# A change to a kernel

A Trainium2 kernel in Tile. Each change is traced through the code before it is run; then its result is given, and at the end why.

## The inputs

From the reference program:

~~~python
D_MODEL = 2048
BATCH = 1
SEQ = 512
DEPTH = 1
CHUNK = 64
PLE_DIM = 256
DN_HEADS = 16
DN_HEAD_DIM = 128
DN_WIDTH = DN_HEADS * DN_HEAD_DIM
SHORT_CONV = 4
CONV_CH = D_MODEL
CONV_KERNEL = 31
N_BRANCHES = 2
EPS = 1e-6
IN_SIZES = (3 * DN_WIDTH,
            DN_WIDTH,
            DN_HEADS,
            DN_HEADS,
            2 * CONV_CH,
            CONV_CH,
            N_BRANCHES * D_MODEL)
IN_COLS = sum(IN_SIZES)
kernel_name = "hybrid_gdn_conformer_streaming_block"
_drawn_inputs = setup_inputs
def setup_inputs(seed: int = 0) -> dict:
    key = jax.random.key(seed)
    ks = jax.random.split(key, 24)
    f32 = jnp.float32
    nrm = lambda k, shape, s: jax.random.normal(k, shape, f32) * s
    gain = lambda k, shape: 1.0 + 0.05 * jax.random.normal(k, shape, f32)
    dt = jnp.exp(jax.random.uniform(ks[7], (DEPTH, DN_HEADS), f32, np.log(1e-3), np.log(1e-1)))
    return {
        "x": nrm(ks[0], (BATCH, SEQ, D_MODEL), 1.0),
        "p": nrm(ks[1], (DEPTH, BATCH, SEQ, PLE_DIM), 1.0),
        "g_pre": gain(ks[2], (DEPTH, D_MODEL)),
        "w_in": nrm(ks[3], (DEPTH, D_MODEL, IN_COLS), D_MODEL ** -0.5),
        "b_gate": nrm(ks[4], (DEPTH, N_BRANCHES * D_MODEL), 0.02),
        "w_conv_qkv": nrm(ks[5], (DEPTH, SHORT_CONV, 3 * DN_WIDTH), SHORT_CONV ** -0.5),
        "a_log": jnp.log(jax.random.uniform(ks[6], (DEPTH, DN_HEADS), f32, 1.0, 16.0)),
        "dt_bias": dt + jnp.log(-jnp.expm1(-dt)),
        "g_dn_out": gain(ks[8], (DEPTH, DN_HEAD_DIM)),
        "w_dw": nrm(ks[9], (DEPTH, CONV_KERNEL, CONV_CH), CONV_KERNEL ** -0.5),
        "b_dw": nrm(ks[10], (DEPTH, CONV_CH), 0.02),
        "ln_g": gain(ks[11], (DEPTH, CONV_CH)),
        "ln_b": nrm(ks[12], (DEPTH, CONV_CH), 0.02),
        "w_br_a": nrm(ks[13], (DEPTH, DN_WIDTH, D_MODEL), DN_WIDTH ** -0.5),
        "w_br_b": nrm(ks[14], (DEPTH, CONV_CH, D_MODEL), CONV_CH ** -0.5),
        "w_out": nrm(ks[15], (DEPTH, D_MODEL, D_MODEL), D_MODEL ** -0.5),
        "g_post": gain(ks[16], (DEPTH, D_MODEL)),
        "w_ple_gate": nrm(ks[17], (DEPTH, D_MODEL, D_MODEL), D_MODEL ** -0.5),
        "w_ple_proj": nrm(ks[18], (DEPTH, PLE_DIM, D_MODEL), PLE_DIM ** -0.5),
        "g_ple": gain(ks[19], (DEPTH, D_MODEL)),
    }
def setup_inputs(seed=0):
    import zlib
    import numpy as np
    out = dict(_drawn_inputs(seed))
    spreads = {}
    factors = {'b_gate': 8.0, 'b_dw': 4.292, 'ln_g': 3.024, 'ln_b': 8.0}
    for name, (base, spread) in spreads.items():
        noise = np.random.default_rng([zlib.crc32(name.encode()), seed]).standard_normal(out[name].shape)
        drawn = base * np.exp(spread * noise) if base else spread * noise
        out[name] = __import__('jax').numpy.asarray(drawn.astype(out[name].dtype))
    for name, factor in factors.items():
        out[name] = (out[name] * factor).astype(out[name].dtype)
    return out
~~~

## The kernel

This version passes the check below. Parts that the changes do not touch are left out, as marked.

~~~python
from collections import deque
from contextlib import ExitStack
import numpy as np
import concourse.bass as bass
import concourse.tile as tile
from concourse import mybir
F32 = mybir.dt.float32
F32R = mybir.dt.float32r
AF = mybir.ActivationFunctionType
ALU = mybir.AluOpType
AX = mybir.AxisListType.X
P = 128
T = 512
NTT = T // P
D = 2048
NK = D // P
NH = 16
CHUNK = 64
EPS = 1e-6
PLE = 256
TAPS = 31
LOP = 23
HP = 4
CP = 6
QKV_TILES = 48
Z_TILE0 = 48
BA_TILE = 64
# ... lines 28 to 30 left out
V_GPRE = 0
V_CONV = V_GPRE + NK
V_DW = V_CONV + QKV_TILES * 4
V_BG = V_DW + NK * TAPS
V_BDW = V_BG + 32
V_LNG = V_BDW + NK
V_LNB = V_LNG + NK
V_GDN = V_LNB + NK
V_ALOG = V_GDN + 1
V_DT = V_ALOG + NH
V_COLS = V_DT + NH
C_ID = 0
C_SWAP = 128
C_CUM = 256
C_BLK = 384
C_HALF0 = 512
C_HALF1 = 640
C_ONES = 768
C_TRI = 896
C_VI = 960
C_COLS = 1216
# ... lines 52 to 70 left out
def _body(ctx, tc, A, out):
    nc = tc.nc
    PSUM = bass.MemoryType.PSUM
    mm = nc.tensor.matmul
    const = ctx.enter_context(tc.tile_pool(name="const", bufs=1, side="right"))
    rawp = ctx.enter_context(tc.tile_pool(name="rawp", bufs=3, side="right"))
    ring = ctx.enter_context(tc.tile_pool(name="ring", bufs=4))
    hpool = ctx.enter_context(tc.tile_pool(name="hpool", bufs=32))
    slots = ctx.enter_context(tc.tile_pool(name="slots", bufs=21, side="right"))
    small = ctx.enter_context(tc.tile_pool(name="small", bufs=2, side="right"))
    dram = ctx.enter_context(tc.tile_pool(name="dram", bufs=1, space=bass.MemoryType.DRAM))
    cst = const.tile([P, C_COLS], F32, name="cst")
    vec = const.tile([P, V_COLS], F32, name="vec")
    nc.sync.dma_start(cst[:, 0:P], A["consts"][:, 0:P])
    ident = cst[:, C_ID:C_ID + P]
    half_c = const.tile([P, 8], F32, name="half_c")
    nc.gpsimd.memset(half_c, 0.5)
    mhalf_c = const.tile([P, 8], F32, name="mhalf_c")
    nc.gpsimd.memset(mhalf_c, -0.5)
    pin = tc.keep_in_program_order
    def cc(col, n=P):
        return cst[:, col:col + n]
    def vv(col, n=1):
        return vec[:, col:col + n]
    prep_src = deque()
    prepped = deque()
    def prep():
        if not prep_src:
            return
        src = prep_src.popleft()
        raw = rawp.tile([P, 1024], F32, tag="raw", name="raw", bufs=3)
        nc.sync.dma_start(raw, src)
        for q in range(2):
            rq = raw[:, q * T:(q + 1) * T]
            w = ring.tile([P, 1024], F32R, tag="w", name="w")
# ... lines 106 to 109 left out
    def next_piece():
        while len(prepped) < 3 and prep_src:
            prep()
        return prepped.popleft()
    jobs = deque()
    active = []
    def spawn(gen, period, key=None):
        active.append([gen, period, period, key])
    def tick():
        for a in list(active):
            a[2] -= 1
            if a[2] <= 0:
                steps = next(a[0], "end")
                if steps == "end":
                    active.remove(a)
                else:
                    a[2] = steps or a[1]
    def finish(key=None):
        while any(key is None or a[3] == key for a in active):
            for a in list(active):
                if (key is None or a[3] == key) and next(a[0], "end") == "end":
                    active.remove(a)
    def run_jobs():
        while jobs:
            jobs.popleft()()
    gps_ctx = ExitStack()
    gps = gps_ctx.enter_context(tc.tile_pool(name="gps", bufs=2, space=PSUM, side="right"))
    def w_in_tile(t):
        return A["w_in"][t]
    def gemm_cm(src, rhs, evac):
        if src is not None:
            prep_src.extend([src[0], src[1]])
        def job():
            ps = gps.tile([P, T], F32, tag="g", name="g")
            for qt in range(4):
                hi, lo = next_piece()
                for kk in range(4):
                    k = qt * 4 + kk
                    rh, rl = rhs[k]
                    wh = hi[:, kk * P:(kk + 1) * P]
                    wl = lo[:, kk * P:(kk + 1) * P]
                    mm(ps, wh, rh, start=(k == 0), stop=False)
                    tick()
                    mm(ps, wh, rl, start=False, stop=False)
                    tick()
                    mm(ps, wl, rh, start=False, stop=(k == NK - 1))
                    tick()
            evac(ps)
        jobs.append(job)
    hT = []
    pe_dram = dram.tile([4, NTT, P, T], F32, name="pe_dram")
    def embed_in():
        pT = []
        for k in range(2):
            pr = slots.tile([P, T], F32, tag="s", name="pr")
            nc.sync.dma_start(pr, A["pT"][k])
            ph = slots.tile([P, T], F32R, tag="s", name="ph")
            nc.scalar.copy(ph, pr)
            pl = slots.tile([P, T], F32R, tag="s", name="pl")
            nc.vector.tensor_tensor(pl, pr, ph.bitcast(F32), ALU.subtract)
            pT.append((ph, pl))
        return pT
    def embed(j, pT, xps):
        ps = [xps.tile([P, T], F32, tag="xp", name="e_ps") for _ in range(NTT)]
# ... lines 174 to 181 left out
        for tt in range(NTT):
            e = slots.tile([P, T], F32, tag="s", name="e_sb")
# ... lines 184 to 186 left out
    def load_x():
        with tc.tile_pool(name="xin", bufs=1) as xin, tc.tile_pool(name="xps", bufs=6, space=PSUM) as xps:
            xs = []
            H = D // 2
# ... lines 191 to 194 left out
            for tt in range(NTT):
                xt = xin.tile([P, D], F32, name=f"x{tt}")
# ... lines 197 to 202 left out
                ss = small.tile([P, 2], F32, tag="xss", name="xss")
                junk = xin.tile([P, H], F32, name="xjunk")
                for hf in range(2):
                    nc.scalar.activation(junk, xt[:, hf * H:(hf + 1) * H], AF.Square, accum_out=ss[:, hf:hf + 1])
                ms = small.tile([P, 1], F32, tag="xms", name="xms")
                nc.vector.tensor_tensor(ms, ss[:, 0:1], ss[:, 1:2], ALU.add)
                nc.vector.tensor_scalar(ms, ms, 1.0 / D, EPS, ALU.mult, ALU.add)
                rs = small.tile([P, 1], F32, tag="xrs", name="xrs")
# ... lines 211 to 218 left out
            for k in range(NK):
                ps = xps.tile([P, T], F32, tag="xp", name="xp")
                for tt in range(NTT):
                    nc.tensor.transpose(ps[:, tt * P:(tt + 1) * P], xs[tt][:, k * P:(k + 1) * P], ident)
                hh = hpool.tile([P, T], F32R, tag="h", name="hh")
                hl = hpool.tile([P, T], F32R, tag="h", name="hl")
# ... lines 225 to 231 left out
    hd = heads_ctx.enter_context(tc.tile_pool(name="hd", bufs=2))
    wps = heads_ctx.enter_context(tc.tile_pool(name="wps", bufs=2, space=PSUM))
    sps = heads_ctx.enter_context(tc.tile_pool(name="sps", bufs=4, space=PSUM))
    hp1 = heads_ctx.enter_context(tc.tile_pool(name="hp1", bufs=1))
    TH = [P, NTT, NH]
    beta = hp1.tile(TH, F32, name="beta")
    neg_eg = hp1.tile(TH, F32, name="neg_eg")
    eg_sw = hp1.tile(TH, F32, name="eg_sw")
    ek = hp1.tile(TH, F32, name="ek")
    eS = hp1.tile([P, 2, NTT, NH], F32, name="eS")
    e_dram = dram.tile([NH // 2, P, 512], F32, name="e_dram")
    u_dram = dram.tile([NK, P, T], F32, name="u_dram")
    Tc = hp1.tile([P, 8, 64], F32, name="Tc")
    nc.gpsimd.memset(Tc, 0.0)
    VP = hp1.tile([P, 8, 2, 64], F32, name="VP")
    nc.gpsimd.memset(VP, 0.0)
    Xz = [[hp1.tile([P, P], F32, name=f"Xz{i}{par}") for par in range(2)] for i in range(2)]
    vz = [[hp1.tile([P, P], F32, name=f"vz{i}{par}") for par in range(2)] for i in range(2)]
# ... lines 250 to 253 left out
    def beta_decay(ps):
        sb = hd.tile([32, T], F32, tag="cv", name="ba_cm")
        nc.scalar.copy(sb, ps[0:32, :])
        yield
        pt = wps.tile([P, T], F32, tag="w", name="ba_t")
# ... lines 259 to 264 left out
        scratch = [slots.tile([P, 8, n], F32, tag="s", name="ba_s") for _ in range(2)]
        taken = [0]
        def tl(nm):
            taken[0] += 1
            return scratch[(taken[0] - 1) // 8][:, (taken[0] - 1) % 8, :]
# ... lines 270 to 276 left out
        ea = hp1.tile([P, NH], F32, name="ea")
# ... lines 278 to 298 left out
        g = hp1.tile(TH, F32, name="g_log")
# ... lines 300 to 303 left out
        pc = wps.tile([P, T], F32, tag="w", name="gc_ps")
# ... lines 305 to 309 left out
        gc = hp1.tile(TH, F32, name="gc")
# ... lines 311 to 321 left out
        pw = wps.tile([P, T], F32, tag="w", name="sw_ps")
        mm(pw[:, 0:n], cc(C_SWAP), eg, start=True, stop=True)
        nc.vector.tensor_copy(eg_sw.rearrange("p t h -> p (t h)"), pw[:, 0:n])
        blk = hp1.tile([P, P], F32R, name="blk")
        nc.vector.tensor_copy(blk, cc(C_BLK))
        gh = hp1.tile(TH, F32R, name="gh")
        nc.vector.tensor_copy(gh, g)
        gl = hp1.tile(TH, F32R, name="gl")
        nc.vector.tensor_tensor(gl, g, gh.bitcast(F32), ALU.subtract)
        tri = cst[:, C_TRI:C_TRI + 64].unsqueeze(1).unsqueeze(1).broadcast_to([P, 2, NTT, 64])
        for gi in range(NH // 2):
            tg = []
            for eng, src, tag in ((nc.vector, gh, "ke"), (nc.gpsimd, gl, "vh")):
                t = hd.tile([P, 2, NTT, 64], F32R, tag=tag, name="tg", bufs=2)
# ... lines 336 to 340 left out
            pr = wps.tile([P, T], F32, tag="w", name="r_ps")
# ... lines 342 to 344 left out
            ed = hd.tile([P, 2, NTT, 64], F32, tag="W", name="E_mk", bufs=1)
# ... lines 346 to 356 left out
    def conv4(ps, ct):
        y = hd.tile([P, T], F32, tag="cv", name="cv")
        w0 = V_CONV + ct * 4
        nc.scalar.activation(y, ps, AF.Copy, scale=vv(w0 + 3))
        for s in range(1, 4):
            nc.vector.scalar_tensor_tensor(y[:, s:], ps[:, 0:T - s], vv(w0 + 3 - s), y[:, s:], ALU.mult, ALU.add)
        return y
    hstate = [dict() for _ in range(NH)]
    def evac_k(h):
        def f(ps):
            y = conv4(ps, 16 + h)
            kc = hd.tile([P, T], F32, tag="kc", name="kc", bufs=2)
            nc.scalar.activation(kc, y, AF.Silu)
            kq = hd.tile([P, NTT, 4, 64], F32, tag="kq", name="kq", bufs=4)
            nc.gpsimd.tensor_copy(kq[:, :, 0::3, :], kc.rearrange("p (t x i) -> p t x i", x=2, i=64))
            hstate[h].update(kc=kc, kq=kq)
        return f
    def evac_q(h):
        def f(ps):
            y = conv4(ps, h)
            nc.scalar.activation(hstate[h]["kq"][:, :, 1:3, :], y.rearrange("p (t x i) -> p t x i", x=2, i=64), AF.Silu)
        return f
    def evac_v(h):
        def f(ps):
            y = conv4(ps, 32 + h)
            vc = hd.tile([P, T], F32, tag="vc", name="vc", bufs=2)
            nc.scalar.activation(vc, y, AF.Silu)
            hstate[h].update(vc=vc)
        return f
    def evac_z(h):
        def f(ps):
            z = hd.tile([P, T], F32, tag="za", name="za", bufs=3)
            nc.scalar.activation(z, ps, AF.Silu)
            hstate[h].update(z=z)
        return f
    def head_scan(g, hh, G):
# ... lines 393 to 396 left out
        O = hd.tile([P, NTT, P], F32, tag="O", name="O", bufs=2)
        S = None
        for c in range(8):
# ... lines 400 to 405 left out
            else:
                pa = sps.tile([P, P], F32, tag="s", name="psA")
# ... lines 408 to 412 left out
            pb = sps.tile([P, P], F32, tag="s", name="psB")
            mm(pb, VP[:, x, :, :].rearrange("p x i -> p (x i)"), X, start=True, stop=True)
            yield
            if c < 7:
                nc.scalar.activation(vt[a:a + 64, :], pb[a:a + 64, :], AF.Copy, scale=c_all[a:a + 64, x:x + 1])
                yield 2
                pS = sps.tile([P, P], F32, tag="s", name="psS")
                mm(pS, ke[:, tt, :], vt, start=True, stop=True)
                S2 = hd.tile([P, P], F32, tag="S", name="S", bufs=4)
# ... lines 422 to 425 left out
                S = S2
# ... lines 427 to 431 left out
        ms = hd.tile([P, NTT], F32, tag="ms", name="ms")
        junk = hd.tile([P, P], F32, tag="junk", name="junk", bufs=1)
# ... lines 434 to 436 left out
        rs = hd.tile([P, NTT], F32, tag="ors", name="ors")
        nc.vector.scalar_tensor_tensor(rs, ms, 1.0 / P, G["epsq"][:, hh * NTT:(hh + 1) * NTT], ALU.mult, ALU.add)
        rs2 = hd.tile([P, NTT], F32, tag="ors2", name="ors2")
# ... lines 440 to 446 left out
        po = wps.tile([P, NTT, 2, 64], F32, tag="w", name="po")
# ... lines 448 to 452 left out
        oa = slots.tile([P, T], F32, tag="s", name="oa")
# ... lines 454 to 458 left out
    def group(g):
        G = dict(ke=[], vh=[])
        E = hd.tile([P, 2, NTT, 64], F32, tag="E", name="E", bufs=1)
        nc.sync.dma_start(E.rearrange("p h t i -> p (h t i)"), e_dram[g])
        sk = hd.tile([P, 8], F32, tag="sk", name="sk")
        sq = hd.tile([P, 8], F32, tag="sq", name="sq")
        nk = hd.tile([P, 8], F32, tag="nk", name="nk")
        c_all = hd.tile([P, 8], F32, tag="c_all", name="c_all")
        W = hd.tile([P, 8, 2, 64], F32, tag="W", name="W", bufs=1)
        Ec = E.rearrange("p h t i -> p (h t) i")
        junk = hd.tile([P, P], F32, tag="junk", name="junk", bufs=1)
# ... lines 470 to 473 left out
        for hh, h, s4, kq, kc, vc in heads:
            pk = wps.tile([P, NTT, P], F32, tag="w", name="pk")
# ... lines 476 to 480 left out
            ke = hd.tile([P, NTT, P], F32, tag="ke", name="ke", bufs=2)
# ... lines 482 to 485 left out
            rk = hd.tile([P, NTT], F32, tag="rk", name="rk")
            nc.vector.reciprocal(rk, sk[:, s4])
            nc.vector.tensor_tensor(c_all[:, s4], rk, beta[:, :, h], ALU.mult)
            nc.gpsimd.tensor_tensor(Ec[:, s4, :], E[:, hh], c_all[:, s4].unsqueeze(2).broadcast_to([P, NTT, 64]), ALU.mult)
        for hh, h, s4, kq, kc, vc in heads:
            yield
            pq = wps.tile([P, NTT, P], F32, tag="w", name="pq")
# ... lines 493 to 497 left out
        for hh, h, s4, kq, kc, vc in heads:
            pv = wps.tile([P, NTT, P], F32, tag="w", name="pv")
# ... lines 500 to 502 left out
            vh = hd.tile([P, NTT, P], F32, tag="vh", name="vh", bufs=2)
            nc.vector.tensor_tensor(vh, pv, nk[:, s4].unsqueeze(2).broadcast_to([P, NTT, P]), ALU.mult)
            G["vh"].append(vh)
        yield
        pgs = []
        for hh, h, s4, kq, kc, vc in heads:
            pg = wps.tile([P, NTT, 2, 64], F32, tag="w", name="pg")
            for c in range(8):
                tt, par = divmod(c, 2)
                a = 64 * par
                pair = kq[:, tt, 0:2, :] if par == 0 else kq[:, tt, 3:1:-1, :]
                mm(pg[a:a + 64, tt, :, :], kq[:, tt, 3 * par, :], pair, start=True, stop=True)
            pgs.append(pg)
        yield 6
        for hh, h, s4, kq, kc, vc in heads:
            nc.vector.scalar_tensor_tensor(W[:, s4, 0, :], pgs[hh][:, :, 0, :], -1.0, Ec[:, s4, :], ALU.mult, ALU.mult)
            nc.vector.tensor_tensor(W[:, s4, 1, :], pgs[hh][:, :, 1, :], Ec[:, s4, :], ALU.mult)
        pe = wps.tile([P, T], F32, tag="w", name="pe")
        mm(pe[:, 0:8], cc(C_SWAP), sq, start=True, stop=True)
        epsq = hd.tile([P, 8], F32, tag="epsq", name="epsq")
        nc.vector.tensor_scalar(epsq, pe[:, 0:8], EPS, EPS * P, ALU.add, ALU.mult)
        G.update(epsq=epsq, c=c_all)
        U = W[:, :, 0, :]
        QK = W[:, :, 1, :]
        Ud = hd.tile([P, 32, 4, 8], F32, tag="Ud", name="Ud", bufs=1)
        for qd in range(4):
            r = slice(32 * qd, 32 * qd + 32)
            b = 32 * (qd % 2)
            nc.scalar.copy(Ud[r], U[r, :, b:b + 32].rearrange("p x s -> p s x").unsqueeze(2).broadcast_to([32, 32, 4, 8]))
        yield
        VT = hd.tile([P, 32, 8], F32, tag="VT", name="VT", bufs=1)
        nc.gpsimd.tensor_copy(VT.rearrange("p j i -> p (j i)"), cc(C_VI, 256))
        UT = hd.tile([P, 32, 32], F32, tag="UT", name="UT", bufs=1)
        UTf = UT.rearrange("p m j -> p (m j)")
# ... lines 537 to 539 left out
        prod = hd.tile([P, 256], F32, tag="prod", name="prod", bufs=1)
# ... lines 541 to 554 left out
        Vd = hd.tile([P, 8, 4, 8], F32, tag="Vd", name="Vd", bufs=1)
        nc.vector.transpose(Vd.rearrange("p i r x -> p (i r x)"), VT.rearrange("p j i -> p i j"))
        yield
        for qd in (0, 2, 1, 3):
            r = slice(32 * qd, 32 * qd + 32)
            b, par = 32 * (qd % 2), qd // 2
            dst = VP[r, :, par, b:b + 32]
# ... lines 562 to 564 left out
        pz = wps.tile([P, 8, 64], F32, tag="w", name="pz")
        py = wps.tile([P, 8, 32], F32, tag="w", name="py")
        for x in range(8):
            for a in (0, 64):
                mm(py[a + 32:a + 64, x, :], U[a:a + 32, x, 32:64], Tc[a:a + 32, x, 0:32], start=True, stop=True)
        for x in range(8):
            for a in (0, 64):
                mm(pz[a:a + 64, x, :], Tc[a:a + 64, x, :], QK[a:a + 64, x, :], start=True, stop=True)
        yield 6
        Y = hd.tile([P, 8, 32], F32, tag="Y", name="Y", bufs=1)
        for a in (0, 64):
            nc.scalar.copy(Y[a + 32:a + 64], py[a + 32:a + 64])
        for par in range(2):
            r = slice(64 * par, 64 * par + 64)
            nc.scalar.copy(VP[r, :, 1 - par, :], pz[r])
        yield 8
        pd = wps.tile([P, 8, 2, 32], F32, tag="w", name="pd")
        for x in range(8):
            for a in (0, 64):
                mm(pd[a:a + 32, x], Y[a + 32:a + 64, x, :], VP[a + 32:a + 64, x, :, 32:64], start=True, stop=True)
        yield 6
        for par in range(2):
            r = slice(64 * par, 64 * par + 32)
            nc.scalar.copy(VP[r, :, par, 32:64], pd[r, :, par, :])
            v = VP[r, :, 1 - par, 32:64]
            nc.vector.tensor_tensor(v, v, pd[r, :, 1 - par, :], ALU.add)
        yield
        scans = [head_scan(g, hh, G) for hh in range(2)]
        while scans:
            wait = None
            for s in list(scans):
                got = next(s, "end")
                if got == "end":
                    scans.remove(s)
                else:
                    wait = got
            yield wait
    for g in range(NH // 2):
        pair = (2 * g, 2 * g + 1)
        for h in pair:
            gemm_cm(w_in_tile(16 + h), hT, evac_k(h))
            gemm_cm(w_in_tile(h), hT, evac_q(h))
            gemm_cm(w_in_tile(32 + h), hT, evac_v(h))
        jobs.append(lambda g=g: spawn(group(g), HP, "heads"))
        for h in pair:
            gemm_cm(w_in_tile(Z_TILE0 + h), hT, evac_z(h))
    u_t = [None] * NK
    done = [0]
    acc = []
    sg_t = {}
    cpool = [slots, "s"]
    def evac_glu_b(i):
        def f(ps):
            sg = cpool[0].tile([P, T], F32, tag=cpool[1], name="sg")
            nc.scalar.activation(sg, ps, AF.Sigmoid)
            sg_t[i] = sg
        return f
    def dwconv(i, u):
        w0 = V_DW + i * TAPS
        y = cpool[0].tile([P, T], F32, tag=cpool[1], name="uc")
# ... lines 625 to 629 left out
        if i == 0:
            acc.append(slots.tile([P, T], F32, tag="s", name="acc"))
            nc.gpsimd.tensor_copy(acc[0], y)
        else:
            nc.gpsimd.tensor_tensor(acc[0], acc[0], y, ALU.add)
        nc.sync.dma_start(u_dram[i], y)
        done[0] += 1
    def evac_glu_a(i):
        def f(ps):
            u = sg_t.pop(i)
            nc.vector.tensor_tensor(u, ps, u, ALU.mult)
            spawn(dwconv(i, u), CP)
        return f
    def glu_pair(i):
        gemm_cm(w_in_tile(GLU_TILE0 + 16 + i), hT, evac_glu_b(i))
        gemm_cm(w_in_tile(GLU_TILE0 + i), hT, evac_glu_a(i))
    mixed = [None] * NK
    gate_b = [None] * NK
    def evac_gate(dst, i, col, pool=None):
        def f(ps):
            gt = (pool or slots).tile([P, T], F32, tag="s2" if pool else "s", name="gt")
            nc.scalar.activation(gt, ps, AF.Sigmoid, bias=vv(V_BG + col))
            dst[i] = gt
        return f
    def gate_a(i):
        gemm_cm(w_in_tile(GATE_TILE0 + i), hT, evac_gate(mixed, i, i))
# ... lines 656 to 662 left out
    lop = s2_ctx.enter_context(tc.tile_pool(name="lop", bufs=LOP))
    s2 = s2_ctx.enter_context(tc.tile_pool(name="s2", bufs=40 - LOP))
    cpool[:] = [s2, "s2"]
    def low(n, name, dt=F32R):
        return lop.tile([P, T], dt, tag="lop", name=name) if n < LOP else s2.tile([P, T], dt, tag="s2", name=name)
    oT = []
    def split_oa():
        for h in range(NH):
            oh = low(2 * h, "oh")
            nc.scalar.copy(oh, o_a[h])
            ol = low(2 * h + 1, "ol")
            nc.vector.tensor_tensor(ol, o_a[h], oh.bitcast(F32), ALU.subtract)
            oT.append((oh, ol))
            yield
    spawn(split_oa(), 7, "oa")
    def evac_ya(i):
        def f(ps):
            nc.vector.tensor_tensor(mixed[i], ps, mixed[i], ALU.mult)
        return f
    gate_a(4)
    glu_pair(1)
    jobs.append(lambda: finish("oa"))
    nglu = 2
    for i in range(NK):
        gemm_cm(A["w_br_a"][i], oT, evac_ya(i))
        if i + 5 < NK:
# ... lines 689 to 695 left out
    def layer_norm():
        while done[0] < NK:
            yield
        for i in range(NK):
            u_t[i] = s2.tile([P, T], F32, tag="s2", name="ur")
            nc.sync.dma_start(u_t[i], u_dram[i])
            yield
        pm = lps.tile([P, T], F32, tag="l", name="mean_ps")
        mm(pm, ones, acc[0], start=True, stop=True)
        mean = low(0, "mean", F32)
        nc.vector.tensor_scalar(mean, pm, 1.0 / D, None, ALU.mult)
        acc2 = low(0, "acc2", F32)
        for i in range(NK):
            u = u_t[i]
            (nc.gpsimd if i % 3 == 2 else nc.vector).tensor_tensor(u, u, mean, ALU.subtract)
            sq = low(0, "lsq", F32) if i else acc2
            nc.scalar.activation(sq, u, AF.Square)
            if i:
                (nc.vector if i % 2 else nc.gpsimd).tensor_tensor(acc2, acc2, sq, ALU.add)
            yield
        yield
        pvr = lps.tile([P, T], F32, tag="l", name="var_ps")
        for tt in range(NTT):
            mm(pvr[:, tt:tt + 1], acc2[:, tt * P:(tt + 1) * P], ones[:, 0:1], start=True, stop=True)
        yield
        var = lnp.tile([P, NTT], F32, name="var")
        nc.vector.tensor_scalar(var, pvr[:, 0:NTT], 1.0 / D, EPS, ALU.mult, ALU.add)
        rst = lnp.tile([P, NTT], F32, name="rst")
        nc.gpsimd.tensor_tensor(rst, var, mhalf_c[:, 0:NTT], ALU.pow)
        dg = low(0, "dg", F32)
        for tt in range(NTT):
# ... lines 727 to 729 left out
        prs = lps.tile([P, T], F32, tag="l", name="rstd_ps")
        mm(prs, ones, dg, start=True, stop=True)
        rstd = low(0, "rstd", F32)
        nc.scalar.copy(rstd, prs)
        yield
        for i in range(NK):
# ... lines 736 to 738 left out
            yield
            while zb[i] is None:
                yield
            nc.vector.tensor_tensor(u, u, zb[i], ALU.mult)
            uh = low(0, "uh")
            nc.scalar.copy(uh, u)
            ul = low(LOP if i < 33 - LOP else 0, "ul")
            nc.vector.tensor_tensor(ul, u, uh.bitcast(F32), ALU.subtract)
            uT[i] = (uh, ul)
            yield
    def evac_zb(i):
        def f(ps):
            z = low(0, "zb", F32)
            nc.scalar.activation(z, ps, AF.Silu)
            zb[i] = z
        return f
    jobs.append(lambda: spawn(layer_norm(), 10))
    for i in range(NK):
        gemm_cm(w_in_tile(ZB_TILE0 + i), hT, evac_zb(i))
    mixT = [None] * NK
    def evac_yb(i):
        def f(ps):
            gt = gate_b[i]
            nc.vector.tensor_tensor(gt, ps, gt, ALU.mult)
            m = mixed[i]
            nc.vector.tensor_tensor(m, m, gt, ALU.add)
            added.add(i)
        return f
    added = set()
    AW = {n: [None] * 4 for n in ("A11", "S1", "S2", "S3", "S4")}
    CC = [None] * 8
    Sf = {}
    LO, HI = slice(0, 256), slice(256, 512)
    def sw_split(pool, tag, src):
        hi = pool.tile([P, T], F32R, tag=tag, name="oph")
        nc.scalar.copy(hi, src)
        lo = pool.tile([P, T], F32R, tag=tag, name="opl")
        nc.vector.tensor_tensor(lo, src, hi.bitcast(F32), ALU.subtract)
        return hi, lo
    def halves(k2):
        for n in range(2):
            yield 2 * k2 + n, slice(n * 256, n * 256 + 256)
    def combine(k2):
        ah = hpool.tile([P, T], F32R, tag="h", name="ah")
        al = hpool.tile([P, T], F32R, tag="h", name="al")
        s1 = slots.tile([P, T], F32, tag="s", name="sf")
        for kk, c in halves(k2):
            while not (kk in added and kk + 8 in added):
                yield
            nc.vector.tensor_tensor(s1[:, c], mixed[kk][:, HI], mixed[kk + 8][:, HI], ALU.subtract)
            nc.scalar.copy(ah[:, c], mixed[kk][:, LO])
            nc.vector.tensor_tensor(al[:, c], mixed[kk][:, LO], ah[:, c].bitcast(F32), ALU.subtract)
            yield
        AW["A11"][k2] = (ah, al)
        AW["S1"][k2] = sw_split(hpool, "h", s1)
        yield
        s3_ = slots.tile([P, T], F32, tag="s", name="sf")
        s4 = slots.tile([P, T], F32, tag="s", name="sf")
        for kk, c in halves(k2):
            nc.vector.tensor_tensor(s3_[:, c], mixed[kk][:, LO], mixed[kk][:, HI], ALU.subtract)
            nc.vector.tensor_tensor(s1[:, c], s1[:, c], mixed[kk][:, LO], ALU.subtract)
        yield
        for kk, c in halves(k2):
            nc.vector.tensor_tensor(s4[:, c], mixed[kk + 8][:, LO], s1[:, c], ALU.add)
        AW["S2"][k2] = sw_split(slots, "s", s1)
        yield
        AW["S4"][k2] = sw_split(slots, "s", s4)
        Sf[k2] = s3_
        yield
# ... lines 808 to 810 left out
    def split_mixed():
        for k2 in range(4):
            yield from combine(k2)
    def split_s3():
        for k2 in range(4):
            AW["S3"][k2] = sw_split(s3, "s3", Sf.pop(k2))
            yield
    order = [k + 8 * n for k in range(8) for n in range(2)]
    AHEAD = 5
    def gate_b_tile(i, pool):
        gemm_cm(w_in_tile(GATE_TILE0 + 16 + i), hT, evac_gate(gate_b, i, 16 + i, pool))
    gate_b_tile(order[0], None)
    gate_b_tile(order[1], None)
    jobs.append(finish)
    for n in range(2, AHEAD):
        gate_b_tile(order[n], s2)
    for n, i in enumerate(order):
        if n + AHEAD < NK:
            gate_b_tile(order[n + AHEAD], s2)
        elif n + AHEAD == NK:
            jobs.append(lambda: spawn(mix, 6, "mix"))
        gemm_cm(A["w_br_b"][i], uT, evac_yb(i))
    mix = split_mixed()
    lnp_ctx = ExitStack()
    lnp = lnp_ctx.enter_context(tc.tile_pool(name="lnp", bufs=1))
    lps = lnp_ctx.enter_context(tc.tile_pool(name="lps", bufs=2, space=PSUM))
# ... lines 837 to 840 left out
    s3 = ctx.enter_context(tc.tile_pool(name="s3", bufs=20))
    fps = ctx.enter_context(tc.tile_pool(name="fps", bufs=8, space=PSUM))
    fsm = ctx.enter_context(tc.tile_pool(name="fsm", bufs=1))
    LOW, HIGH, ALL = (0, 1), (2, 3), (0, 1, 2, 3)
    SLOT, HP_, S3_ = (slots, "s"), (hpool, "h"), (s3, "s3")
    def unit(home, name, dt=F32):
        return home[0].tile([P, T], dt, tag=home[1], name=name)
    def bcast_row(src, j, home=S3_):
        t = unit(home, "grow")
        nc.scalar.dma_start(t, src[:, j * T:(j + 1) * T].broadcast_to([P, T]))
        return t
    def inv_rms(ss, tag):
        n = ss.shape[1]
        tot = fsm.tile([P, n], F32, name="tot" + tag)
        nc.vector.tensor_reduce(tot, ss, AX, ALU.add)
        nc.vector.tensor_scalar(tot, tot, 1.0 / D, EPS, ALU.mult, ALU.add)
        r = fsm.tile([P, n], F32, name="rms" + tag)
        nc.gpsimd.tensor_tensor(r, tot, mhalf_c[:, 0:n], ALU.pow)
        return r
    WO = A["w_out"]
    B11, B12, B22, B21 = range(4)
    entries = deque()
    sources = deque()
    pieces = deque()
    tb = {}
    count = [0]
    def load(jp, blk, q):
        loads[0] += 1
        if early[0] or loads[0] % 4:
            raw = rawp.tile([P, 1024], F32, tag="raw", name="raw", bufs=3)
        else:
            raw = s3.tile([P, 1024], F32, tag="rw", name="rw", bufs=1)
        nc.sync.dma_start(raw, WO[jp, blk, q])
        return raw
    early = [True]
    loads = [0]
    def acc(t, jp, blk, q):
        nc.gpsimd.dma_start(t, WO[jp, blk, q], accum_op=ALU.add)
    def e_a(jp, q):
        early[0] = jp == 0
        b11 = load(jp, B11, q)
        b12 = load(jp, B12, q)
        early[0] = False
        t = tb[q] = s3.tile([P, 1024], F32, tag="t", name="t", bufs=4)
        nc.vector.tensor_tensor(t, b11, b12, ALU.add)
        return [b11, t]
    def e_63(jp, q):
        acc(tb[q], jp, B22, q)
        return [tb[q], load(jp, B22, q)]
    def sum_t3(jp, q, b22):
        b12 = load(jp, B12, q)
        nc.vector.tensor_tensor(b12, b12, b22, ALU.add)
        return b12
    def e_b(jp, q):
        acc(tb[q], jp, B22, q)
        b22 = load(jp, B22, q)
        return [tb[q], sum_t3(jp, q, b22), b22]
    def e_p7(jp, q):
        return [sum_t3(jp, q, load(jp, B22, q))]
    def e_p2(jp, q):
        acc(tb[q], jp, B21, q)
        return [load(jp, B21, q)]
    def e_t(jp, q):
        return [tb[q]]
    def e_c(jp, q):
        return e_p2(jp, q) + [tb[q]]
    def split_piece():
        src = sources.popleft()
        n = count[0]
        count[0] += 1
        two = []
        for m in range(2):
            if n < 8:
                two.append(ring.tile([P, 1024], F32R, tag="w", name="wsp") if n % 3 < 2 else
                           s3.tile([P, 1024], F32R, tag="wx", name="wsp", bufs=5))
            elif n % 2 == 0:
                two.append(ring.tile([P, 1024], F32R, tag="w", name="wsp"))
            else:
                two.append(s3.tile([P, 1024], F32R, tag="wx", name="wsp", bufs=5))
        hi, lo = two
        nc.scalar.copy(hi, src)
        nc.vector.tensor_tensor(lo, src, hi.bitcast(F32), ALU.subtract)
        pieces.append((hi, lo))
    def next_piece_sw():
        ahead = 3 if count[0] < 10 else 4
        while len(pieces) < ahead and (sources or entries):
            while len(sources) < 2 and entries:
                sources.extend(entries.popleft()())
            split_piece()
        return pieces.popleft()
    OPND = {"P1": "A11", "Q5": "S1", "P7": "S3", "P6": "S2", "P3": "S4", "P2": "A12", "Q4": "A22"}
    def stage(entry, jp):
        for q in range(4):
            entries.append(lambda q=q: entry(jp, q))
    def mms(ps, pr, piece, q, t):
        wh, wl = piece
        for n in range(2):
            kk = 2 * q + n
            c = slice(n * T, n * T + T)
            lh, ll = mix_opnd(OPND[pr], kk, t)
            mm(ps, lh, wh[:, c], start=kk == 0, stop=False)
            mm(ps, lh, wl[:, c], start=False, stop=False)
            mm(ps, ll, wh[:, c], start=False, stop=kk == 7)
    def bank():
        return fps.tile([P, T], F32, tag="f", name="f")
    def run(products, side=None):
        ps = {}
        for q in range(4):
            for pr in products:
                piece = next_piece_sw()
                if q == 0:
                    ps[pr] = [bank() for _ in range(2)]
                for t in range(2):
                    mms(ps[pr][t], pr, piece, q, t)
                if side:
                    side()
        return ps
    def snap(home, ps):
        t = unit(home, "snap")
        nc.scalar.copy(t, ps)
        return t
    def add(dst, a, b):
        nc.vector.tensor_tensor(dst, a, b, ALU.add)
        return dst
    def minus(dst, a, b):
        nc.vector.tensor_tensor(dst, a, b, ALU.subtract)
        return dst
    x1 = [[None] * 4 for _ in range(NTT)]
    x1T = {}
    ssm = fsm.tile([P, NTT, 4], F32, name="ssm")
    ssp = fsm.tile([P, NTT, 5], F32, name="ssp")
    def rows(t, tt, j):
        return t[tt * P:(tt + 1) * P, j * T:(j + 1) * T]
    def out_fin(jp, gp):
        def f(tt, n, c):
            j = 2 * jp + n
            junk = unit(S3_, "fjunk")
            nc.scalar.activation(junk, c, AF.Square, accum_out=ssm[:, tt, j:j + 1])
            nc.vector.tensor_tensor(c, c, gp[n], ALU.mult)
            x1[tt][j] = c
        return f
    def mix_opnd(name, kk, t):
        if name in ("A12", "A22"):
            c = (256 if name == "A22" else 0) + t * P
            return [x[:, c:c + P] for x in CC[kk]]
        c = (kk % 2) * 256 + t * P
        return [x[:, c:c + P] for x in AW[name][kk // 2]]
    def x1_lhs(k, tt):
        b = (k % 2) * 256 + (tt % 2) * P
        return [t[:, b:b + P] for t in x1T[k // 2, tt // 2]]
    def load_x_again(tts, home):
        xr = {}
        for j in range(4):
            for tt in tts:
                xr[tt, j] = unit(home, "xr")
                nc.sync.dma_start(xr[tt, j], rows(A["x"], tt, j))
        return xr
    def post(tts, xr):
        rm = inv_rms(ssm[:, tts[0]:tts[0] + 2, :], f"m{tts[0]}")
        for j in range(4):
# ... lines 1001 to 1003 left out
            for k2 in (2 * j, 2 * j + 1):
                ps = fps.tile([P, T], F32, tag="f", name="x1t")
                for n in range(4):
                    k = 2 * k2 + n // 2
                    nc.tensor.transpose(ps[:, n * P:(n + 1) * P], x1[tts[n % 2]][j][:, (k % 4) * P:(k % 4 + 1) * P], ident)
                xh = unit(HP_, "xh", F32R)
                nc.scalar.copy(xh, ps)
                xl = unit(HP_, "xl", F32R)
                nc.vector.tensor_tensor(xl, ps, xh.bitcast(F32), ALU.subtract)
                x1T[k2, tts[0] // 2] = (xh, xl)
                yield
    def stepper(gen, n=1):
        def f(k=None):
            for _ in range(n):
                next(gen, None)
        return f
    def drain(gen):
        for _ in gen:
            pass
    for e, jp in ((e_a, 0), (e_b, 0), (e_c, 0), (e_a, 1), (e_63, 1), (e_p2, 1), (e_p7, 1), (e_t, 1)):
        stage(e, jp)
    def opening():
        yield from mix
        yield from split_s3()
    gen = opening()
    ps = run(("P1", "Q5"), stepper(gen, 2))
    drain(gen)
    s1 = [snap(S3_, x) for x in ps["P1"]]
    s5 = [snap(S3_, x) for x in ps["Q5"]]
    gp = [bcast_row(A["g_post"], j) for j in (0, 1)]
    fin = out_fin(0, gp)
    ps = run(("P6", "P7", "P3"))
    u2 = [add(unit(S3_, "u2"), ps["P6"][t], s1[t]) for t in range(2)]
    d = [minus(unit(S3_, "d"), s5[t], u2[t]) for t in range(2)]
    u3 = [add(u2[t], ps["P7"][t], u2[t]) for t in range(2)]
    for t in range(2):
        fin(t, 1, add(d[t], ps["P3"][t], d[t]))
        fin(2 + t, 1, minus(s5[t], s5[t], u3[t]))
    ps = run(("P2", "Q4"))
    for t in range(2):
        fin(t, 0, add(s1[t], ps["P2"][t], s1[t]))
    for t in range(2):
        fin(2 + t, 0, add(u3[t], ps["Q4"][t], u3[t]))
    ps = run(("P1", "Q5"))
    s1 = [snap(SLOT, x) for x in ps["P1"]]
    s5 = [snap(SLOT, x) for x in ps["Q5"]]
    gp = [bcast_row(A["g_post"], j) for j in (2, 3)]
    fin = out_fin(1, gp)
    xr = load_x_again(LOW, HP_)
    ps = run(("P6", "P3"))
    u2 = [add(unit(SLOT, "u2"), ps["P6"][t], s1[t]) for t in range(2)]
    for t in range(2):
        d = minus(unit(SLOT, "d"), s5[t], u2[t])
        fin(t, 1, add(d, ps["P3"][t], d))
    ps = run(("P2",))
    for t in range(2):
        fin(t, 0, add(s1[t], ps["P2"][t], s1[t]))
    pgen = post(LOW, xr)
    ps = run(("P7",), stepper(pgen))
    u3 = [add(u2[t], ps["P7"][t], u2[t]) for t in range(2)]
    for t in range(2):
        fin(2 + t, 1, minus(s5[t], s5[t], u3[t]))
    xr = load_x_again(HIGH, SLOT)
    prep_src.extend(A["w_ple_gate"][j, kp] for j in (0, 0, 1, 2) for kp in range(8))
    ps = run(("Q4",), stepper(pgen, 3))
    drain(pgen)
    for t in range(2):
        fin(2 + t, 0, add(u3[t], ps["Q4"][t], u3[t]))
    def gemm_tm(lhs, evac, tts=ALL, side=None):
        ps = {tt: bank() for tt in tts}
        for k in range(NK):
# ... lines 1075 to 1077 left out
            for tt in tts:
                lh, ll = lhs(k, tt)
                mm(ps[tt], lh, wh, start=k == 0, stop=False)
                mm(ps[tt], lh, wl, start=False, stop=False)
                mm(ps[tt], ll, wh, start=False, stop=k == NK - 1)
        for tt in tts:
            evac(tt, ps[tt])
    e_t4 = [[None] * 4 for _ in range(NTT)]
    def load_e(j):
        for tt in range(NTT):
            e_t4[tt][j] = unit(S3_ if j < 2 else SLOT, "e")
            nc.sync.dma_start(e_t4[tt][j], pe_dram[j, tt])
    held = []
    hold_raw = {}
    def hold(k):
        if k % 2 == 0:
            hold_raw[0] = rawp.tile([P, 1024], F32, tag="raw", name="raw", bufs=3)
            nc.sync.dma_start(hold_raw[0], A["w_ple_gate"][3, k // 2])
        rq = hold_raw[0][:, (k % 2) * T:(k % 2 + 1) * T]
        if k < 14:
            pool, tag, bufs = (s3, "t", 4) if k < 4 else (s3, "rw", 1) if k < 5 else (s3, "wx", 5) if k < 10 else (ring, "w", 4)
            w = pool.tile([P, 1024], F32R, tag=tag, name="wh", bufs=bufs)
            hi, lo = w[:, 0:T], w[:, T:]
        else:
            home = S3_ if k == 14 else SLOT
            hi, lo = unit(home, "hih", F32R), unit(home, "loh", F32R)
        nc.scalar.copy(hi, rq)
        nc.vector.tensor_tensor(lo, rq, hi.bitcast(F32), ALU.subtract)
        held.append((hi, lo))
    def ple_last(gp):
        def f(tt, ps):
            e = e_t4[tt][3]
            sg = slots.tile([P, T], F32, tag="s", name="fsg")
            for h in range(2):
                c = slice(h * 256, h * 256 + 256)
                nc.scalar.activation(sg[:, c], ps[:, c], AF.Sigmoid)
                nc.vector.tensor_tensor(e[:, c], sg[:, c], e[:, c], ALU.mult)
                junk = slots.tile([P, T], F32, tag="s", name="fjunk")
                nc.scalar.activation(junk[:, c], e[:, c], AF.Square, accum_out=ssp[:, tt, 3 + h:4 + h])
            nc.vector.tensor_tensor(sg, e, gp, ALU.mult)
            e_t4[tt][3] = sg
        return f
    def ple_evac(j, gp):
        def f(tt, ps):
            sg = slots.tile([P, T], F32, tag="s", name="fsg")
            nc.scalar.activation(sg, ps, AF.Sigmoid)
            s = e_t4[tt][j]
            nc.vector.tensor_tensor(s, sg, s, ALU.mult)
            junk = slots.tile([P, T], F32, tag="s", name="fjunk")
            nc.scalar.activation(junk, s, AF.Square, accum_out=ssp[:, tt, j:j + 1])
            nc.vector.tensor_tensor(s, s, gp, ALU.mult)
        return f
    gp = bcast_row(A["g_ple"], 0)
    load_e(0)
    pgen = post(HIGH, xr)
    gemm_tm(x1_lhs, ple_evac(0, gp), LOW, stepper(pgen))
    for _ in pgen:
        pass
# ... lines 1136 to 1139 left out
    load_e(3)
    gemm_tm(x1_lhs, ple_evac(2, bcast_row(A["g_ple"], 2)), ALL, lambda k: hold(k) if k < 12 else None)
    last = ple_last(bcast_row(A["g_ple"], 3))
    for k in range(12, NK):
        hold(k)
    for tt in range(NTT):
        ps = fps.tile([P, T], F32, tag="f", name="f")
        for k in range(NK):
            wh, wl = held[k]
            lh, ll = x1_lhs(k, tt)
            mm(ps, lh, wh, start=k == 0, stop=False)
            mm(ps, lh, wl, start=False, stop=False)
            mm(ps, ll, wh, start=False, stop=k == NK - 1)
        last(tt, ps)
        rp = inv_rms(ssp[:, tt:tt + 1, :], f"p{tt}")
        for j in range(4):
            s = e_t4[tt][j]
            nc.vector.scalar_tensor_tensor(s, s, rp, x1[tt][j], ALU.mult, ALU.add)
            nc.sync.dma_start(out[tt * P:(tt + 1) * P, j * T:(j + 1) * T], s)
def _cm_tiles(w, cols):
    t = np.stack([w[:, c:c + P] for c in cols])
    return np.ascontiguousarray(t.reshape(len(cols), 2, 8, P, P).transpose(0, 1, 3, 2, 4).reshape(len(cols), 2, P, 8 * P))
def _tm_tiles(w):
    k = w.shape[0] // (2 * P)
    return np.ascontiguousarray(w.reshape(k, 2, P, 4, T).transpose(3, 0, 2, 1, 4).reshape(4, k, P, 2 * T))
def _sw_tiles(w):
    t = w.reshape(2, 4, 2, P, 2, 2, T).transpose(4, 0, 5, 1, 3, 2, 6)
    t = np.stack([t[:, 0, 0], t[:, 0, 1], t[:, 1, 1], t[:, 1, 0]], axis=1)
    return np.ascontiguousarray(t.reshape(2, 4, 4, P, 2 * T))
def _cols(v):
    return v.reshape(-1, P).T
def kernel(**inputs):
    import concourse.bacc as _bacc
    from concourse.bass_utils import run_bass_kernel_spmd as _run
    a = {k: np.asarray(v)[0] for k, v in inputs.items()}
    w_in = a["w_in"]
# ... lines 1176 to 1182 left out
    arrays = {
# ... lines 1184 to 1189 left out
        "w_br_b": _cm_tiles(a["w_br_b"], [c * P for c in range(NK)]),
        "w_out": _sw_tiles(a["w_out"]),
        "w_ple_gate": _tm_tiles(a["w_ple_gate"]),
        "w_ple_proj": _tm_tiles(a["w_ple_proj"])[:, 0],
        "g_post": np.ascontiguousarray(a["g_post"].reshape(1, D)),
        "g_ple": np.ascontiguousarray(a["g_ple"].reshape(1, D)),
    }
    nc = _bacc.Bacc("TRN2", target_bir_lowering=False, num_devices=1, dynamic_dma_scratch_size=1024)
    feed, aps = {}, {}
    for name, arr in arrays.items():
        arr = np.ascontiguousarray(arr)
        feed[f"in_{name}"] = arr
        aps[name] = nc.dram_tensor(f"in_{name}", arr.shape, mybir.dt.from_np(arr.dtype), kind="ExternalInput").ap()
    out = nc.dram_tensor("out_0_dram", (T, D), F32, kind="ExternalOutput").ap()
# ... lines 1204 to 1209 left out
~~~

## The check

Each version is built for the chip and then run in the instruction-level simulator with its race detector on. The run must end, and the outputs must be finite and agree with the reference within bounds. A version can fail by a data race, a semaphore race, a deadlock, NaN or inf, wrong values, a read of memory that it has not written, or a refusal by the build. The simulator fills memory that was never written with NaN and refuses most reads of bytes that still belong to an earlier tile. Tile gives a tile its slot at its first write; tiles of one tag take their slots in the order in which the code first writes them, while other ready work may be reordered; a deadlock over slots is found when the kernel is built.

## Change 1, to the kernel above

~~~diff
--- before.py
+++ after.py
@@ -679,9 +679,40 @@
         def f(ps):
             nc.vector.tensor_tensor(mixed[i], ps, mixed[i], ALU.mult)
         return f
+    WO = A["w_out"]
+    B11, B12, B22, B21 = range(4)
+    T1, T2, T3, T4 = range(4)
+    sums = dram.tile([2, 4, 4, P, 1024], F32, name="wo_sums")
+    def presum():
+        for jp in range(2):
+            for q in range(4):
+                cs = [slice(n * T, n * T + T) for n in range(2)]
+                a = [slots.tile([P, T], F32, tag="s", name="wsum") for n in range(2)]
+                def take(t, blk, add):
+                    for n in range(2):
+                        nc.gpsimd.dma_start(t[n], WO[jp, blk, q][:, cs[n]], **(dict(accum_op=ALU.add) if add else {}))
+                        yield
+                def give(t, m):
+                    for n in range(2):
+                        nc.gpsimd.dma_start(sums[jp, m, q][:, cs[n]], t[n])
+                        yield
+                yield from take(a, B11, False)
+                b = [slots.tile([P, T], F32, tag="s", name="wsum") for n in range(2)]
+                yield from take(b, B12, False)
+                yield from take(a, B12, True)
+                yield from take(b, B22, True)
+                yield from give(a, T1)
+                yield from give(b, T3)
+                yield from take(a, B22, True)
+                yield 24
+                yield from give(a, T2)
+                yield from take(a, B21, True)
+                yield 24
+                yield from give(a, T4)
     gate_a(4)
     glu_pair(1)
     jobs.append(lambda: finish("oa"))
+    jobs.append(lambda: spawn(presum(), 10, "presum"))
     nglu = 2
     for i in range(NK):
         gemm_cm(A["w_br_a"][i], oT, evac_ya(i))
@@ -857,53 +888,24 @@
         r = fsm.tile([P, n], F32, name="rms" + tag)
         nc.gpsimd.tensor_tensor(r, tot, mhalf_c[:, 0:n], ALU.pow)
         return r
-    WO = A["w_out"]
-    B11, B12, B22, B21 = range(4)
+    OPND = {"P1": "A11", "Q5": "S1", "P7": "S3", "P6": "S2", "P3": "S4", "P2": "A12", "Q4": "A22"}
+    WHICH = {"P1": (WO, B11), "P2": (WO, B21), "P3": (WO, B22),
+             "Q5": (sums, T1), "P6": (sums, T2), "P7": (sums, T3), "Q4": (sums, T4)}
     entries = deque()
     sources = deque()
     pieces = deque()
-    tb = {}
     count = [0]
-    def load(jp, blk, q):
+    loads = [0]
+    def load(jp, pr, q):
+        n = loads[0]
         loads[0] += 1
-        if early[0] or loads[0] % 4:
+        if n < 3 or n % 8 in (1, 4, 7):
             raw = rawp.tile([P, 1024], F32, tag="raw", name="raw", bufs=3)
         else:
-            raw = s3.tile([P, 1024], F32, tag="rw", name="rw", bufs=1)
-        nc.sync.dma_start(raw, WO[jp, blk, q])
-        return raw
-    early = [True]
-    loads = [0]
-    def acc(t, jp, blk, q):
-        nc.gpsimd.dma_start(t, WO[jp, blk, q], accum_op=ALU.add)
-    def e_a(jp, q):
-        early[0] = jp == 0
-        b11 = load(jp, B11, q)
-        b12 = load(jp, B12, q)
-        early[0] = False
-        t = tb[q] = s3.tile([P, 1024], F32, tag="t", name="t", bufs=4)
-        nc.vector.tensor_tensor(t, b11, b12, ALU.add)
-        return [b11, t]
-    def e_63(jp, q):
-        acc(tb[q], jp, B22, q)
-        return [tb[q], load(jp, B22, q)]
-    def sum_t3(jp, q, b22):
-        b12 = load(jp, B12, q)
-        nc.vector.tensor_tensor(b12, b12, b22, ALU.add)
-        return b12
-    def e_b(jp, q):
-        acc(tb[q], jp, B22, q)
-        b22 = load(jp, B22, q)
-        return [tb[q], sum_t3(jp, q, b22), b22]
-    def e_p7(jp, q):
-        return [sum_t3(jp, q, load(jp, B22, q))]
-    def e_p2(jp, q):
-        acc(tb[q], jp, B21, q)
-        return [load(jp, B21, q)]
-    def e_t(jp, q):
-        return [tb[q]]
-    def e_c(jp, q):
-        return e_p2(jp, q) + [tb[q]]
+            raw = s3.tile([P, 1024], F32, tag="rw", name="rw", bufs=5)
+        src, blk = WHICH[pr]
+        nc.sync.dma_start(raw, src[jp, blk, q])
+        sources.append(raw)
     def split_piece():
         src = sources.popleft()
         n = count[0]
@@ -922,16 +924,13 @@
         nc.vector.tensor_tensor(lo, src, hi.bitcast(F32), ALU.subtract)
         pieces.append((hi, lo))
     def next_piece_sw():
-        ahead = 3 if count[0] < 10 else 4
-        while len(pieces) < ahead and (sources or entries):
-            while len(sources) < 2 and entries:
-                sources.extend(entries.popleft()())
+        while len(sources) < 5 and entries:
+            load(*entries.popleft())
+        while len(pieces) < (3 if count[0] < 10 else 4) and sources:
             split_piece()
+            if entries:
+                load(*entries.popleft())
         return pieces.popleft()
-    OPND = {"P1": "A11", "Q5": "S1", "P7": "S3", "P6": "S2", "P3": "S4", "P2": "A12", "Q4": "A22"}
-    def stage(entry, jp):
-        for q in range(4):
-            entries.append(lambda q=q: entry(jp, q))
     def mms(ps, pr, piece, q, t):
         wh, wl = piece
         for n in range(2):
@@ -1020,41 +1019,48 @@
     def drain(gen):
         for _ in gen:
             pass
-    for e, jp in ((e_a, 0), (e_b, 0), (e_c, 0), (e_a, 1), (e_63, 1), (e_p2, 1), (e_p7, 1), (e_t, 1)):
-        stage(e, jp)
+    for jp, prs in ((0, ("P1", "P2", "Q5", "P6", "P3", "P7", "Q4")), (1, ("P1", "Q5", "P6", "P3", "P2", "P7", "Q4"))):
+        entries.extend((jp, pr, q) for pr in prs for q in range(4))
     def opening():
         yield from mix
         yield from split_s3()
     gen = opening()
-    ps = run(("P1", "Q5"), stepper(gen, 2))
+    ps = run(("P1",), stepper(gen, 4))
     drain(gen)
     s1 = [snap(S3_, x) for x in ps["P1"]]
-    s5 = [snap(S3_, x) for x in ps["Q5"]]
     gp = [bcast_row(A["g_post"], j) for j in (0, 1)]
     fin = out_fin(0, gp)
-    ps = run(("P6", "P7", "P3"))
-    u2 = [add(unit(S3_, "u2"), ps["P6"][t], s1[t]) for t in range(2)]
+    ps = run(("P2",))
+    for t in range(2):
+        fin(t, 0, add(unit(S3_, "c11"), ps["P2"][t], s1[t]))
+    ps = run(("Q5",))
+    s5 = [snap(S3_, x) for x in ps["Q5"]]
+    ps = run(("P6",))
+    u2 = [add(s1[t], ps["P6"][t], s1[t]) for t in range(2)]
     d = [minus(unit(S3_, "d"), s5[t], u2[t]) for t in range(2)]
+    ps = run(("P3",))
+    for t in range(2):
+        fin(t, 1, add(d[t], ps["P3"][t], d[t]))
+    ps = run(("P7",))
     u3 = [add(u2[t], ps["P7"][t], u2[t]) for t in range(2)]
     for t in range(2):
-        fin(t, 1, add(d[t], ps["P3"][t], d[t]))
         fin(2 + t, 1, minus(s5[t], s5[t], u3[t]))
-    ps = run(("P2", "Q4"))
-    for t in range(2):
-        fin(t, 0, add(s1[t], ps["P2"][t], s1[t]))
+    ps = run(("Q4",))
     for t in range(2):
         fin(2 + t, 0, add(u3[t], ps["Q4"][t], u3[t]))
-    ps = run(("P1", "Q5"))
+    ps = run(("P1",))
     s1 = [snap(SLOT, x) for x in ps["P1"]]
-    s5 = [snap(SLOT, x) for x in ps["Q5"]]
     gp = [bcast_row(A["g_post"], j) for j in (2, 3)]
     fin = out_fin(1, gp)
+    ps = run(("Q5",))
+    s5 = [snap(SLOT, x) for x in ps["Q5"]]
     xr = load_x_again(LOW, HP_)
-    ps = run(("P6", "P3"))
+    ps = run(("P6",))
     u2 = [add(unit(SLOT, "u2"), ps["P6"][t], s1[t]) for t in range(2)]
+    d = [minus(unit(SLOT, "d"), s5[t], u2[t]) for t in range(2)]
+    ps = run(("P3",))
     for t in range(2):
-        d = minus(unit(SLOT, "d"), s5[t], u2[t])
-        fin(t, 1, add(d, ps["P3"][t], d))
+        fin(t, 1, add(d[t], ps["P3"][t], d[t]))
     ps = run(("P2",))
     for t in range(2):
         fin(t, 0, add(s1[t], ps["P2"][t], s1[t]))
@@ -1095,7 +1101,7 @@
             nc.sync.dma_start(hold_raw[0], A["w_ple_gate"][3, k // 2])
         rq = hold_raw[0][:, (k % 2) * T:(k % 2 + 1) * T]
         if k < 14:
-            pool, tag, bufs = (s3, "t", 4) if k < 4 else (s3, "rw", 1) if k < 5 else (s3, "wx", 5) if k < 10 else (ring, "w", 4)
+            pool, tag, bufs = (s3, "rw", 5) if k < 5 else (s3, "wx", 5) if k < 10 else (ring, "w", 4)
             w = pool.tile([P, 1024], F32R, tag=tag, name="wh", bufs=bufs)
             hi, lo = w[:, 0:T], w[:, T:]
         else:
~~~

### Trace

1. Hunks, in the diff's order.
 - Hunk 1a: names `WO`, `B11..B21`, `T1..T4`, and DRAM tile `sums` [2,4,4,P,1024].
 - Hunk 1b: generator `presum`, using `slots` tag "s" and gpsimd DMAs, some with `accum_op`. It is spawned after `finish("oa")`.
 - Hunk 2: `WHICH`, a new `load`, and tag "rw" from 1 to 5 buffers. Tag "t" and the `e_*` functions are removed.
 - Hunk 3: `next_piece_sw` keeps up to five sources.
 - Hunk 4: new `entries` order, and `run` calls of one product each, with the combinations moved.
 - Hunk 5: `hold` uses "rw" for k < 5.

2. Values of the sums. For each jp, q: `a` = B11 and `b` = B12. Then `take(a, B12, True)` gives B11+B12, and `take(b, B22, True)` gives B12+B22. These are stored as T1 and T3. `a` += B22 is stored as T2, and `a` += B21 as T4. The old code used `b11+b12` for Q5, plus B22 for P6, `b12+b22` for P7, and plus B21 for Q4. `WHICH` maps Q5, P6, P7, Q4 to T1, T2, T3, T4 and P1, P2, P3 to B11, B21, B22. The host stack order [0,0],[0,1],[1,1],[1,0] matches B11, B12, B22, B21, as before. The sums are equal and in the same addition order.

3. Are the accumulating DMAs ordered? The Trainium skill's DMA page warns that an accumulate reads its destination and later writes it, and that the same queue does not order two DMAs; a completion wait is needed. `a[n]` is written by B11, read and written by B12, read by `give`, then accumulated again. All of these name the tile `t[n]` through Tile, which records RAW, WAR and WAW and emits the semaphores. The yields 10 and 24 carry no ordering and need not. The closures over `cs`, `jp`, `q` are consumed within their own iteration.

4. Legality of these DMAs. They are issued from gpsimd, where accumulate is allowed. Both sides are F32, [128,512], with rows of 2 KiB contiguous bytes. They need 128 runs, no more than the old [128,1024] accumulate needed. No PSUM operand and no repeated destination element occur.

5. Who writes `sums` before `load` reads it? m covers T1, T3, T2, T4, jp 0..1, q 0..3, and both halves: all 32 blocks. Is the generator exhausted before the first load? One (jp,q) has 20 plain yields of period 10 plus two of 24, about 248 ticks, so 8 trips take about 1984. A `gemm_cm` gives 48 ticks, so about 41 jobs. After the spawn come 16 `w_br_a` jobs, the interleaved gates and GLU, and 16 `zb` jobs. Even if that were short, the unkeyed `jobs.append(finish)` drains every active generator before the w_out phase. The DRAM tile is tracked like `u_dram`, so each SP read waits for its writers. This closes.

6. Slots of tag "s", 21 of them. `finish("oa")` traces the last reads of all 16 `o_a` tiles before presum starts. Then `acc[0]` (1) and `mixed` live: 5 at first, and at most 16 when i + 5 reaches 15. Presum adds `a` (2) and `b` (2). The peak is at most 1 + 16 + 4 = 21, the size of the pool. For the next q, new `a` tiles are needed. The old `b` is last used by `give(b, T3)` and the old `a` by `give(a, T4)`, both traced earlier, so nothing must wait on a later-allocated tile. In this phase `sg`/`uc` draw from `cpool` = s2, not slots.

7. Could the two slot gates `gate_b_tile(order[0..1], None)` hit a full pool? By the count in step 5 presum has ended by then, giving 16 + 2 = 18. If presum were still holding slots, its pending DMAs depend only on `WO` and its own tiles, so they would still free them. No cycle.

8. `next_piece_sw`, first call. Loads 0, 1, 2 go to "raw", 3 to "rw", and 4 to "raw" (4 % 8 = 4) while raw has three buffers. Load 4 therefore needs the release of source 0, whose split is traced afterwards. Is that a cycle? The split of source 0 needs load 0, two ring slots and engines ACT/DVE, and nothing from load 4. Only the DMA waits, and the scheduler may place the split first. In the middle, n = 8..13 is rw, raw, rw, rw, raw, rw: four rw against five buffers and two raw against three. At the end, n = 55 (55 % 8 = 7) is raw, and `sources` drains with `entries` empty. 56 entries meet 14 products of 4 pieces.

9. Split buffers: n = 0, 1 ring (4 tiles), 2 wx, 3, 4 ring, and so on, as before. Piece 3 needs ring tiles of piece 0, read by P1 q=0, which does not need piece 3. Pieces are consumed in deque order, so slots free in that order.

10. Does the product order match? jp 0: P1, P2, Q5, P6, P3, P7, Q4 both in `entries` and in the `run` calls. jp 1: P1, Q5, P6, P3, P2, P7, Q4 likewise. Each `run` has one product, so the pieces pop as q 0..3.

11. Operands at trace time. The old opening took 2 products × 2 steps per q; the new takes 1 × 4. `AW["A11"][q]` is therefore met after the same 4q steps. `drain(gen)` precedes P2, which reads `CC`; its assignment is in lines left out, but no generator step remains after the drain, and the same generator served the old P2.

12. In-place algebra, jp 0. `c11 = P2 + s1` is written to a new tile before `u2 = add(s1[t], P6, s1[t])` overwrites s1. `d = s5 - u2` precedes `u3`, which overwrites u2. `fin(t,1)` takes d + P3, and `fin(2+t,1)` takes s5 - u3 after d was read. `fin(2+t,0)` takes u3 + Q4. For jp 1, u2 is a separate tile and s1 survives until P2. All eight x1 entries per jp are set, and rows 0, 1 are complete before `post(LOW)`.

13. Tag "s3", 20 tiles. S3 operands 8, s1 2, gp 2, c11 2, s5 2, d 2 make 18, plus a junk. jp 1: 8 + x1 8 + gp 2 + junk = 19, with the old gp freed after the jp 0 fins. It fits.

14. Slots in jp 1: S2 8 + S4 8 + s1 2 + s5 2 = 20. u2's first write follows P6, which ends S2, so u2 and d fit. After P3, S4 goes. `xr` HIGH then takes 8 beside 8. In hpool, `xr` LOW needs 8 tiles after Q5; A11 and S1 are dead then. PSUM: two banks per run out of 8.

15. SBUF space in s3: the old t 4 + rw 1 = 5 tiles of 4 KiB, the new rw 5 the same. `hold` takes rw for k 0..4: five held, and all source reads in rw were traced before. wx and ring are unchanged.

16. Weighing. No fault was found. The riskiest access is the chain of gpsimd accumulates on `a` and `b` beside the stores to `sums`, closed by Tile's tracking of each `t[n]` and of the DRAM tile. Next is the peak of at most 21 slots, closed by the earlier `give` of each pair. The forecast is that the version passes, with residual doubt over slot scheduling at the full pool.

Verdict before the run: it passes the check (chance of passing: 82 in 100).

### Result

The version passed the check.

## Why change 1 passed

A near version deadlocked:

~~~text
DeadlockException: Deadlock detected!
Tile loh_20094 (needed by I-20096, InstTensorTensor from kernel.py::1111) is waiting for a slot of tag 's3' of pool 's3' (bufs=20); all of that tag's slots are held by c11_17917, c11_17922, d_18081, d_18083, d_18587, d_18589, e_18996, e_18998, e_19000, e_19002, e_19445, e_19447, e_19449, e_19451, grow_20081, hih_20093, snap_17829, snap_17831, snap_18001, snap_18003.
If the tiles on a line above must be live at the same time, raise bufs= for their tag or give some of them another tag.
  line 1210, in kernel: with tile.TileContext(nc) as tc:
~~~

From that version to this one:

~~~diff
--- before.py
+++ after.py
@@ -1058,5 +1058,5 @@
     ps = run(("P6",))
     u2 = [add(unit(SLOT, "u2"), ps["P6"][t], s1[t]) for t in range(2)]
-    d = [minus(unit(S3_, "d"), s5[t], u2[t]) for t in range(2)]
+    d = [minus(unit(SLOT, "d"), s5[t], u2[t]) for t in range(2)]
     ps = run(("P3",))
     for t in range(2):
~~~

The tightest place that the near version tests is tag "s3" of pool `s3`, 20 slots, at the end of the kernel. Eight `x1` tiles of jp 0 stay there until the final `scalar_tensor_tensor`: two `c11`, two `d`, and four `snap` tiles reused in place for `u2`/`u3` and `s5`. `load_e(0)` and the j = 1 tiles add eight. The last `g_ple` row is one `grow`. `hold(14)` takes `hih` and `loh` from `S3_`. That is 8 + 8 + 1 + 2 = 19.

The line that keeps this is jp 1's `d = [minus(unit(SLOT, "d"), s5[t], u2[t]) for t in range(2)]`. These two tiles also become `x1` entries and live to the end.

The near version wrote `unit(S3_, "d")` there, giving 21. Its message lists `d_18587` and `d_18589` among 20 holders, beside `d_18081` and `d_18083`, eight `e`, `grow_20081` and `hih_20093`, with `loh_20094` waiting. The `e` and `x1` tiles are released only after the final sums, which need the last product, and that needs `held[14]`. Hence the cycle.

In `slots`, 8 `x1` + 8 `e` + the k = 15 pair is 18, and `sg` and `junk` fit in 21. The deciding rule, from the message and the code, is that live tiles of one tag must not exceed its `bufs`.

The trace in hindsight. The forecast was right. Steps 2, 3, 5 and 10 carry the verdict: the sums, their tracked tiles, the complete writing of `sums`, and the matching product order all recount. Step 14 counts jp 1's `d` in `slots` without naming what that choice protects. Step 13 stops at jp 1 with 19, and step 15 follows `hold` only through "rw", so the `s3` peak with `e`, `grow`, `hih` and `loh`, also 19, was never formed. Step 11 touched left-out lines that assign `CC` and said so. The pass settles the doubt over a full `slots` pool as far as the build goes; it settles nothing about the chip.

To carry over. When a change moves where an intermediate is allocated and that tile is later updated in place into a long-lived result, count its pool tag through the last phase of the kernel, not only through the phase that creates it.
